# A change to a kernel

A Trainium2 kernel in Tile for eight cores. Each change is traced through the code before it is run; then its result is given, and at the end why.

## The inputs

From the reference program:

~~~python
D_MODEL = 1024
BATCH = 1
SEQ = 512
DEPTH = 1
MLA_HEADS = 8
MLA_NOPE = 64
MLA_ROPE = 32
MLA_V = 64
MLA_QK = MLA_NOPE + MLA_ROPE
MLA_Q_RANK = 384
MLA_KV_RANK = 256
ROPE_THETA = 10000.0
NSA_HEADS = 8
NSA_KV_HEADS = 2
NSA_GROUP = NSA_HEADS // NSA_KV_HEADS
NSA_HEAD_DIM = 64
N_BRANCH = 3
CMP_BLOCK = 32
CMP_STRIDE = 16
CMP_HIDDEN = 128
SEL_BLOCK = 64
SEL_TOP_N = 16
WINDOW = 512
FORCE_SCORE = 1e4
REL_BUCKETS = 32
REL_MAX_DIST = 128
D_FF = 4 * D_MODEL
Q_BLOCK = 128
SEL_Q_BLOCK = 64
EPS = 1e-6
MLA_OUT = MLA_HEADS * MLA_V
NSA_OUT = NSA_HEADS * NSA_HEAD_DIM
MIX_WIDTH = MLA_OUT + NSA_OUT
IN_SPLIT_SIZES = (MLA_Q_RANK, MLA_KV_RANK, MLA_ROPE, NSA_HEADS * NSA_HEAD_DIM,
                  2 * N_BRANCH * NSA_KV_HEADS * NSA_HEAD_DIM, N_BRANCH * NSA_HEADS)
D_IN = sum(IN_SPLIT_SIZES)
kernel_name = "hymba_mla_nsa_hybrid_block"
_drawn_inputs = setup_float32
def setup_float32(seed: int = 0) -> dict:
    key = jax.random.key(0)
    ks = jax.random.split(key, 21)
    L = DEPTH
    def nrm(k, shape, scale):
        return jax.random.normal(k, shape, jnp.float32) * scale
    def gain(k, shape):
        return 1.0 + 0.01 * jax.random.normal(k, shape, jnp.float32)
    return {
        "x": nrm(ks[0], (BATCH, SEQ, D_MODEL), 1.0),
        "ln1_g": gain(ks[1], (L, D_MODEL)),
        "w_in": nrm(ks[2], (L, D_MODEL, D_IN), D_MODEL ** -0.5),
        "mla_cq_norm_g": gain(ks[3], (L, MLA_Q_RANK)),
        "mla_ckv_norm_g": gain(ks[4], (L, MLA_KV_RANK)),
        "mla_w_uq": nrm(ks[5], (L, MLA_Q_RANK, MLA_HEADS * MLA_QK), MLA_Q_RANK ** -0.5),
        "mla_w_ukv": nrm(ks[6], (L, MLA_KV_RANK, MLA_HEADS * (MLA_NOPE + MLA_V)), MLA_KV_RANK ** -0.5),
        "mla_q_gain": gain(ks[7], (L, MLA_QK)),
        "mla_k_gain": gain(ks[8], (L, MLA_QK)),
        "nsa_q_gain": gain(ks[9], (L, NSA_HEAD_DIM)),
        "nsa_k_gain": gain(ks[10], (L, N_BRANCH, NSA_HEAD_DIM)),
        "nsa_cmp_pe": nrm(ks[11], (L, 2, CMP_BLOCK, NSA_HEAD_DIM), 0.1),
        "nsa_cmp_w1": nrm(ks[12], (L, 2, CMP_BLOCK * NSA_HEAD_DIM, CMP_HIDDEN), (CMP_BLOCK * NSA_HEAD_DIM) ** -0.5),
        "nsa_cmp_w2": nrm(ks[13], (L, 2, CMP_HIDDEN, NSA_HEAD_DIM), CMP_HIDDEN ** -0.5),
        "rel_bias": nrm(ks[14], (REL_BUCKETS, NSA_HEADS), 0.5),
        "grp_norm_mla": gain(ks[15], (L, MLA_OUT)),
        "grp_norm_nsa": gain(ks[16], (L, NSA_OUT)),
        "w_o": nrm(ks[17], (L, MIX_WIDTH, D_MODEL), MIX_WIDTH ** -0.5),
        "ln2_g": gain(ks[18], (L, D_MODEL)),
        "w_up": nrm(ks[19], (L, D_MODEL, D_FF), D_MODEL ** -0.5),
        "w_down": nrm(ks[20], (L, D_FF, D_MODEL), D_FF ** -0.5),
    }
def setup_float32(seed=0):
    import zlib
    import numpy as np
    out = dict(_drawn_inputs(seed))
    spreads = {}
    factors = {'ln1_g': 4.749,
     'mla_cq_norm_g': 8.0,
     'mla_ckv_norm_g': 7.623,
     'mla_q_gain': 8.0,
     'mla_k_gain': 8.0,
     'nsa_q_gain': 8.0,
     'nsa_k_gain': 8.0,
     'grp_norm_mla': 8.0,
     'grp_norm_nsa': 8.0,
     'ln2_g': 7.643}
    for name, (base, spread) in spreads.items():
        noise = np.random.default_rng([zlib.crc32(name.encode()), seed]).standard_normal(out[name].shape)
        drawn = base * np.exp(spread * noise) if base else spread * noise
        out[name] = __import__('jax').numpy.asarray(drawn.astype(out[name].dtype))
    for name, factor in factors.items():
        out[name] = (out[name] * factor).astype(out[name].dtype)
    return out
def setup_inputs():
    return {k: jnp.asarray(v).astype(jnp.bfloat16) for k, v in setup_float32(0).items()}
~~~

## The kernel

This version passes the check below. Parts that the changes do not touch are left out, as marked.

~~~python
import math
import ml_dtypes
import numpy as np
import concourse.bass as bass
from concourse import mybir
BF = mybir.dt.bfloat16
F16 = mybir.dt.float16
F32 = mybir.dt.float32
ACT = mybir.ActivationFunctionType
OP = mybir.AluOpType
AX = mybir.AxisListType
EPS = 1e-6
GROUPS = [list(range(8))]
RANKS = ("core_a", "core_b", "hbm")
L = 1024
NEG = -1e30
def input_shard_spec():
    return {
        "mla_w_uq": (None, None, RANKS),
        "mla_w_ukv": (None, None, RANKS),
        "rel_bias": (None, RANKS),
        "w_up": (None, None, "hbm"),
        "w_down": (None, "hbm", None),
        "nsa_cmp_w1": (None, None, ("core_b", "hbm"), None),
        "nsa_cmp_pe": (None, None, ("core_b", "hbm"), None),
    }
def _bucket(n):
    n = np.maximum(n, 0)
    large = 16 + (
        np.log(np.maximum(n, 1).astype(np.float32) / np.float32(16))
        / np.float32(math.log(8.0))
        * np.float32(16)
    ).astype(np.int32)
    return np.where(n < 16, n, np.minimum(large, 31))
# ... lines 35 to 62 left out
class Plan:
    HOP = {"P": 0.22, "V": 0.15, "S": 0.15, "G": 0.2, "D": 0.1}
    def __init__(self, nc):
        self.ops, self.tiles, self.decls = [], {}, {}
        self.wr, self.rd, self.users = {}, {}, {}
    def decl(self, name, make, f32):
        assert name not in self.decls, name
        self.decls[name] = (make, f32)
    def op(self, engs, cost, fn, r, w, at=0.0, lag=0.0, prio=0):
        if not isinstance(cost, tuple):
            cost = (cost,)
        i = len(self.ops)
        deps = set()
        r, w = r.split(), w.split()
        after = {self.wr[n[1:]] for n in r if n[0] == "~"}
        r = [n for n in r if n[0] != "~"]
        for n in r:
            assert n in self.wr, n
            deps.add(self.wr[n])
        for n in w:
            if n in self.wr:
                deps.add(self.wr[n])
            deps.update(self.rd.get(n, ()))
        slots = [n for n in dict.fromkeys(r + w) if n[0] in "@#"]
        for n in slots:
            self.users.setdefault(n, []).append(i)
        new = [n for n in w if n[0] in "@#" and n not in self.wr]
        for n in w:
            self.wr[n], self.rd[n] = i, []
        for n in r:
            self.rd.setdefault(n, []).append(i)
        deps |= after
        deps.discard(i)
        self.ops.append(dict(e=engs, c=dict(zip(engs, cost)), f=fn, d=deps, s=slots, new=new, at=at, lag=lag, a=after, prio=prio))
    def order(self, caps, seed):
        ops = self.ops
        N = len(ops)
        succ = [[] for _ in ops]
        for i, o in enumerate(ops):
            for d in o["d"]:
                succ[d].append(i)
        tail = [0.0] * N
        for i in range(N - 1, -1, -1):
            o = ops[i]
            tail[i] = min(o["c"].values()) + o["lag"] + max([tail[j] + 0.15 - (o["lag"] if i in ops[j]["a"] else 0.0) for j in succ[i]], default=0.0)
        rng = np.random.default_rng(seed)
        scale = 1 + 0.1 * (seed % 4) * rng.random(N)
        tail = [tail[i] * scale[i] + 1000 * ops[i]["prio"] for i in range(N)]
        free = dict(P=11.5, V=11.8, S=11.5, G=18.8, D=18.5)
        end, eng = [None] * N, [None] * N
        ring = {p: [] for p in caps}
        busy = {}
        order, work = [], []
        left = set(range(N))
        slot = {}
        while left:
            cand = {}
            for i in left:
                o = ops[i]
                if any(end[d] is None for d in o["d"]):
                    continue
                t0 = o["at"]
                ts = 0.0
                for n in o["new"]:
                    p = n.split(".")[0]
                    k = len(ring[p]) - caps[p]
                    if k >= 0:
                        us = self.users[ring[p][k]]
                        if any(end[u] is None for u in us):
                            t0 = None
                            break
                        ts = max(ts, max(end[u] for u in us) + 0.2)
                if t0 is None:
                    continue
                slot[i] = ts
                t0 = max(t0, ts)
                best = []
                for e in o["e"]:
                    t = max(t0, free[e])
                    for d in o["d"]:
                        hop = (0.07 if e == "V" else 0.0) if eng[d] == e else self.HOP[eng[d]]
                        t = max(t, end[d] + (0.0 if d in o["a"] else ops[d]["lag"] + hop))
                    if e != "P":
                        for n in o["s"]:
# ... lines 147 to 202 left out
def kernel(tc, ins, outs):
    nc = tc.nc
    V, S, G, P, D = nc.vector, nc.scalar, nc.gpsimd, nc.tensor, nc.sync
    S.preload_act_table_set("natural_log_exp_and_others")
    ET = mybir.EngineType
    with tc.sbuf_pool(name="sb", bufs=1) as sb, tc.sbuf_pool(name="rot", bufs=2) as rot, tc.psum_pool(
        name="ps", bufs=4
    ) as ps, tc.psum_pool(name="pd", bufs=2) as pd, tc.manual_schedule(
        engines={ET.PE, ET.Activation, ET.DVE, ET.Pool, ET.SP}
    ):
        _body(nc, tc, ins, outs[0], V, S, G, P, D, sb, rot, ps, pd)
def _body(nc, tc, ins, out, V, S, G, P, D, sb, rot, ps, pd):
    c_bf, c_oh, c_rope = _consts()
    d_bf, d_oh, d_rope = nc.inline_tensor(c_bf, "cbf"), nc.inline_tensor(c_oh, "coh"), nc.inline_tensor(c_rope, "crope")
    bias_dram = nc.dram_tensor("bias_scratch", [128, L], BF)
    def t_(shape, dt, name, tag=None):
        return sb.tile(shape, dt, name=name, tag=tag or name)
    def bank(shape, dt=F32):
        return ps.tile(shape, dt, name="bank", tag="bank")
    def duo(shape, dt=F32):
        return pd.tile(shape, dt, name="duo", tag="duo")
    def rr(shape, dt, tag, bufs=2):
        return rot.tile(shape, dt, name=tag, tag=tag, bufs=bufs)
    SD, GD, DD = S.dma_start, G.dma_start, D.dma_start
# ... lines 227 to 235 left out
    w2 = t_([128, 2, 64], BF, "w2")
# ... lines 237 to 241 left out
    wn = t_([128, 8, 472], F16, "wn")
    wn_r = wn[:].bitcast(BF)
    V.memset(rb[:], NEG)
    V.memset(gv[:], 1.0)
    SD(out=idt[:], in_=d_bf[:, 0:128])
    SD(out=gv1[:], in_=ins["ln1_g"][0].rearrange("(k p) -> k p", p=128))
    for t in range(4):
        DD(out=x[:, t], in_=xv[:, t])
    spid = D.partition_id()
    DD(out=wl_r, in_=w_in[:, :, bass.ds(spid * 84, 84)])
    g64 = (spid // 4) * 64
    def load_kv(col, br, s):
        DD(out=wn_r[:, :, col : col + 64], in_=w_in[:, :, bass.ds(g64 + (1184 + br * 256 + s * 128), 64)])
    DD(out=wn_r[:, :, 0:64], in_=w_in[:, :, bass.ds(spid * 64 + 672, 64)])
    load_kv(64, 1, 0)
    load_kv(128, 2, 0)
    wq_r = t_([84, 5, 96], BF, "wq_r")
    wkv_r = t_([84, 4, 192], BF, "wkv_r")
    uq, ukv = ins["mla_w_uq"][0], ins["mla_w_ukv"][0]
    V.memset(wq_r[:], 0.0)
    V.memset(wkv_r[:], 0.0)
    DD(out=oh[:], in_=d_oh[:])
    DD(out=rb[0:32], in_=ins["rel_bias"][:, :])
    DD(out=wkv_r[48:84, 0, 0:128], in_=ukv[0:36])
    DD(out=wkv_r[:, 1:3, 0:128], in_=ukv[36:204].rearrange("(s p) c -> p s c", p=84))
    DD(out=wkv_r[0:52, 3, 0:128], in_=ukv[204:256])
    DD(out=wkv_r[52:84, 3, 128:192], in_=d_bf[0:32, 272:336])
    DD(out=wq_r[:, 0:4], in_=uq[0:336].rearrange("(s p) c -> p s c", p=84))
    DD(out=wq_r[0:48, 4], in_=uq[336:384])
    load_kv(344, 0, 0)
    load_kv(408, 0, 1)
    cq, ckv = ins["mla_cq_norm_g"], ins["mla_ckv_norm_g"]
    GD(out=gv[32:36, 0:84], in_=cq[0, 0:336].rearrange("(k p) -> k p", p=84))
    GD(out=gv[36:37, 0:48], in_=cq[0:1, 336:384])
    GD(out=gv[36:37, 48:84], in_=ckv[0:1, 0:36])
    GD(out=gv[37:39, 0:84], in_=ckv[0, 36:204].rearrange("(k p) -> k p", p=84))
    GD(out=gv[39:40, 0:52], in_=ckv[0:1, 204:256])
    GD(out=gv[24:25, :].rearrange("o (a d) -> o a d", a=2), in_=ins["nsa_q_gain"][0:1, :].unsqueeze(1).to_broadcast([1, 2, 64]))
    GD(out=gv[25:26, :], in_=ins["nsa_k_gain"][0:1, 1:3, :].rearrange("a b d -> a (b d)"))
    GD(out=gv[26:27, 0:64], in_=ins["nsa_k_gain"][0, 0:1, :])
    GD(out=gv[8:16], in_=ins["ln2_g"][0].rearrange("(k p) -> k p", p=128))
    GD(out=pe_r[:], in_=ins["nsa_cmp_pe"][0].rearrange("s j d -> j s d"))
    for i, n in enumerate(("mla_q_gain", "mla_k_gain")):
        GD(out=gb[:, i], in_=ins[n][0:1, :].to_broadcast([128, 96]))
    GD(out=rope[:], in_=d_rope[:])
    GD(out=cb[:], in_=d_bf[:, 128:464])
    gpid = G.partition_id()
    gvo = t_([1, 128], BF, "gvo")
    GD(out=gvo[:, 0:64], in_=ins["grp_norm_mla"][0:1, bass.ds(gpid * 64, 64)])
    GD(out=gvo[:, 64:128], in_=ins["grp_norm_nsa"][0:1, bass.ds(gpid * 64, 64)])
    idb = idt[:]
    tri = cb[:, 0:128]
# ... lines 294 to 320 left out
    V.tensor_copy(idf[:], idb)
    def rstd(dst, src, scale):
        n = src.shape[0]
        S.activation(dst, src, ACT.Ln, bias=epst[:n, :], scale=scale)
        S.activation(dst, dst, ACT.Exp, scale=-0.5)
    def fill(dst, n):
        for i in range(n):
            P.matmul(dst, wz[:, 0:128], wz[:, 0 : dst.shape[-1]], start=True, stop=True, skip_group_check=True)
    pl = Plan(nc)
    T = pl.tiles
    st = {}
    op = pl.op
    def B(name, shape, dt=F32):
        pl.decl("@b." + name, lambda: bank(shape, dt), dt == F32)
    def DU(name, shape, dt=F32):
        pl.decl("@d." + name, lambda: duo(shape, dt), dt == F32)
    def RR(name, pool, shape, dt):
        pl.decl("#" + pool + "." + name, lambda: rr(shape, dt, pool, 2), False)
    def pe(n, cols):
        return n * max(cols, 64) / 1950 + 0.02
    def cp(e, o, i):
        S.copy(o, i) if e == "S" else (V if e == "V" else G).tensor_copy(o, i)
    def sc(e, o, i, f):
        if e == "S":
            S.activation(o, i, ACT.Copy, scale=f)
        else:
            (V if e == "V" else G).tensor_scalar(o, i, f, None, op0=OP.mult)
    def sqr(e, o, i):
        if e == "S":
            S.activation(o, i, ACT.Square)
        else:
            (V if e == "V" else G).tensor_tensor(out=o, in0=i, in1=i, op=OP.mult)
    def tt(e, o, a, b, f):
        (V if e == "V" else G).tensor_tensor(out=o, in0=a, in1=b, op=f)
# ... lines 355 to 388 left out
            def f(e, u=u, n=n):
                for k in range(4):
                    P.transpose(T["@b." + n][:, k], x[:, t, 128 * (4 * u + k) : 128 * (4 * u + k) + 128], idb)
# ... lines 392 to 401 left out
        def f(e):
            for k in range(8):
                xk = xT[:, k, tk(t)]
                P.matmul(T["@b.g%d" % t][:], xk, xk, start=k == 0, stop=k == 7)
# ... lines 406 to 415 left out
    def stat(t):
        op("S", 1.15, lambda e: S.activation(junk[:], x[:, t], ACT.Square, accum_out=ss1[:, t : t + 1]), "", "ss%d" % t, at=(11.6, 12.5)[t])
        op("VG", (0.2, 0.4), lambda e: sc(e, dgf[:, t], idf[:], ss1[:, t : t + 1]), "ss%d" % t, "dg%d" % t)
    for t in range(2):
        stat(t)
    for t in range(2, 4):
        gram(t)
    def gain(w, name, a, b, at, costs, engs="VSG", r=""):
        wr = w[:].bitcast(BF)
        for k in range(8):
            op(engs, costs, lambda e, k=k: sc(e, w[:, k, a:b], wr[:, k, a:b], gt1[:, k : k + 1]), r + " gt1", "%s%d" % (name, k), at=at)
    gain(wl, "wl", 0, 84, 15.7, (0.16, 0.26), "VS")
    wl8 = " ".join("wl%d" % k for k in range(8))
    XT = lambda t: "xT%d0 xT%d1 " % (t, t)
# ... lines 430 to 433 left out
            def f(e=None, t=t, u=u, h=h):
                for k in range(8):
                    P.matmul(T["@d.l%d" % h][:, u], wl[:, k], xT[:, k, tk(t)], start=k == 0, stop=k == 7)
# ... lines 437 to 439 left out
        def f(e=None, h=h):
            for u in range(2):
                P.matmul(T["@b.sb%d" % h][:, u], onesf[:], dgf[:, 2 * h + u], start=True, stop=True)
# ... lines 443 to 460 left out
    op("V", 0.14, lambda e: V.tensor_copy(rbb[:], rb[:].to_broadcast([33, 128])), "", "rbb", at=18.6)
    for i in range(2):
# ... lines 463 to 469 left out
        )
        op("SV", (0.48, 0.6), lambda e, i=i: cp(e, bfull[:, 512 * i : 512 * i + 512], T["@b.bf%d" % i][:]), "@b.bf%d" % i, "bf%d" % i)
    bt = t_([128, 256], BF, "bt")
    bc = t_([31, 512], BF, "bc")
# ... lines 474 to 476 left out
    b4 = lambda ap, n: ap.unsqueeze(1).to_broadcast([128, 4, n])
    op("G", 0.35, lambda e: G.tensor_scalar(gsc[:, 0], gb[:, 0], 96**-0.5, None, op0=OP.mult), "", "gs0", at=17.0)
    op("G", 0.2, lambda e: G.tensor_copy(gsc[:, 1], gb[:, 1]), "", "gs1", at=17.0)
    for i in range(2):
        o = 128 * i
        for c, a, b, ra, ga in ((0.35, 0, 64, None, 0), (0.41, 64, 96, 0, 64), (0.28, 96, 112, 32, 80), (0.28, 112, 128, 48, 64)):
            def f(e, i=i, o=o, a=a, b=b, ra=ra, ga=ga):
                dst = tab[:, :, o + a : o + b]
                src = b4(gsc[:, i, ga : ga + b - a], b - a)
                if ra is None:
                    G.tensor_copy(dst, src)
                else:
                    G.tensor_tensor(out=dst, in0=rope[:, :, ra : ra + b - a], in1=src, op=OP.mult)
            op("G", c, f, "gs%d" % i, "tb%d%d" % (i, a))
    TB = " ".join("tb%d%d" % (i, a) for i in range(2) for a in (0, 64, 96, 112))
    def lat_in(e):
        st["c1"] = tc.collective(replica_groups=GROUPS, shared_outs=[lat[:]], sems=1)
        st["c"] = st["c1"].__enter__()
    def lat_go(e):
        st["c"].remote_dma_broadcast_einops(lat[:], lat_s[:], remote_sem=st["c"].sems[0], repeat="R p f -> S p R f")
        G.memset(w1[0:1, 0, 0:1], 0.0)
    def lat_wait(e):
        st["c"].wait_inc(st["c"].sems[0], 16, acquire=[lat[:]])
        st["c1"].__exit__(None, None, None)
    w1 = t_([128, 8, 128], BF, "w1")
    op("G", 0.2, lat_in, "", "c_in")
    op("G", 0.1, lat_go, "ls0 ls1 c_in", "LAT gate1", lag=2.6)
    op("G", 0.1, lat_wait, "LAT", "lat")
    xo = t_([128, 1024], BF, "xo")
    wo = t_([128, 8, 1024], BF, "wo")
    def dma(name, cost, lag, r, *list_):
        op("D", cost, lambda e: [DD(out=o(), in_=i()) for o, i in list_], r, name, lag=lag)
    wnc = lambda a, b: (lambda: wn_r[:, :, a:b])
    wic = lambda br: (lambda: w_in[:, :, bass.ds(g64 + (1184 + br * 256 + 128), 64)])
    dma("BW", 0.7, 2.0, "bf0 bf1", (lambda: bias_dram[:, :], lambda: bfull[:]))
    dma(
        "WV",
        2.0,
        2.8,
        "gate1 ~BW",
        (wnc(192, 256), wic(1)),
        (wnc(256, 320), wic(2)),
        (wnc(320, 344), lambda: w_in[:, :, 1952:1976]),
    )
    dma(
        "BT",
        1.4,
        2.5,
        "BW ~WV",
        (lambda: bt[:], lambda: bass.AP(bias_dram, 512, [[L - 1, 128], [1, 256]])),
        (lambda: bc[:], lambda: bass.AP(bias_dram, 481, [[L - 16, 31], [1, 512]])),
    )
    w1s = lambda s: (lambda: w1[64 * s : 64 * s + 64], lambda: ins["nsa_cmp_w1"][0, s].rearrange("(j d) h -> d j h", d=64))
    dma("W1", 1.2, 2.5, "~BT", w1s(0), w1s(1))
    dma("W2", 0.6, 2.2, "~W1", (lambda: w2[:], lambda: ins["nsa_cmp_w2"][0].rearrange("s h d -> h s d")))
    dma("XO", 0.6, 2.2, "~W2", (lambda: xo[:], lambda: ins["x"][0, bass.ds((spid // 2) * 128, 128), :]))
    wos = lambda h, c: (
        lambda: wo[64 * h : 64 * h + 64, :, 512 * c : 512 * c + 512],
        lambda: ins["w_o"][0, 512 * h : 512 * h + 512, 512 * c : 512 * c + 512].rearrange("(h p) c -> p h c", p=64),
    )
    dma("WOa", 1.2, 3.5, "~XO", wos(0, 0), wos(1, 0))
    gt = t_([128, 40], F32, "gt")
    qs = t_([128, 1], F32, "qs")
    s1q = t_([128, 4], F32, "s1q")
    gto = t_([128, 1], F32, "gto")
    peT = t_([128, 8], F16, "peT")
    B("gv", [128, 40], BF)
    B("gvo", [128, 1], BF)
    B("pe", [128, 8], BF)
    op("P", 0.06, lambda e: P.transpose(T["@b.gv"][:], gv[:], idb[:40, :40]), "", "@b.gv", at=18.0, prio=1)
    op("VS", (0.12, 0.25), lambda e: cp(e, gt[:], T["@b.gv"][:]), "@b.gv", "gt", prio=1)
    op("P", 0.06, lambda e: P.transpose(T["@b.gvo"][:], gvo[:], idb[:1, :1]), "", "@b.gvo", at=21.6, prio=1)
    op("VS", (0.07, 0.2), lambda e: cp(e, gto[:], T["@b.gvo"][:]), "@b.gvo", "gto", prio=1)
    op("P", 0.06, lambda e: P.transpose(T["@b.pe"][:], pe_r[:].rearrange("j s d -> j (s d)"), idb[:8, :8]), "", "@b.pe", at=19.5, prio=1)
    op("VS", (0.07, 0.2), lambda e: cp(e, peT[:], T["@b.pe"][:]), "@b.pe", "peT", prio=1)
    op("V", 0.08, lambda e: V.tensor_tensor(out=s1q[:], in0=s1[:], in1=s1[:], op=OP.mult), "s1", "s1q")
    op("V", 0.07, lambda e: V.tensor_scalar(qs[:], gt[:, 24:25], 0.125, None, op0=OP.mult), "gt", "qs")
    nsq = t_([128, 4, 3, 64], BF, "nsq", "sq")
    nf = t_([128, 4, 3], F32, "nf")
    nh = t_([128, 4, 256], F16, "nh")
    gain(wn, "wq", 0, 192, 17.7, (0.18, 0.35), "VS")
    wq8 = " ".join("wq%d" % k for k in range(8))
    for h in range(2):
# ... lines 560 to 563 left out
            def f(e, t=2 * h + u, u=u, pq=pq):
                for k in range(8):
                    P.matmul(T[pq][:, u], xT[:, k, tk(t)], wn[:, k, 0:192], start=k == 0, stop=k == 7)
# ... lines 567 to 575 left out
    def nfm(e, f):
        V.tensor_tensor(out=nf[:], in0=nf[:], in1=f[:].unsqueeze(2).to_broadcast([128, 4, 3]), op=OP.mult)
# ... lines 578 to 581 left out
        def f(e, t=t):
            V.tensor_tensor(
                out=nh[:, t, 64:256].rearrange("p (c d) -> p c d", c=3),
                in0=T["@b.q%d" % (t // 2)][:, t % 2].rearrange("p (c d) -> p c d", c=3),
                in1=nf[:, t].unsqueeze(2).to_broadcast([128, 3, 64]),
                op=OP.mult,
            )
# ... lines 589 to 606 left out
    MW = " ".join("mw%d" % j for j in range(6))
# ... lines 608 to 612 left out
    E = t_([128, 4, 256], F32, "E")
# ... lines 614 to 619 left out
            def f(e, t=2 * h + u, u=u, pm=pm):
                for s in range(5):
                    P.matmul(T[pm][:, u, 0:128], lat[:, s, tk(t)], wq[:, s], start=s == 0, stop=s == 4)
                for s in range(4):
                    P.matmul(T[pm][:, u, 128:320], lat[:, 4 + s, tk(t)], wkv[:, s], start=s == 0, stop=s == 3)
            op("P", pe(5, 128) + pe(4, 192), f, "lat " + MW, pm)
        for u in range(2):
            def f(e, t=2 * h + u, u=u, pm=pm):
                for s in range(8):
                    P.matmul(T[pm][:, u, 320:322], lsq[:, s, tk(t)], latm[:, s], start=s == 0, stop=s == 7)
# ... lines 630 to 652 left out
    def f(e):
        for t in range(4):
            P.transpose(T["@b.nq"][:, tk(t)], nh[:, t, 0:128], idh[:])
    op("P", pe(4, 128), f, "nhd nh0 nh1 nh2 nh3", "@b.nq")
    def f(e):
        for t in range(4):
            P.transpose(T["@b.nk"][:, tk(t)], nh[:, t, 128:256], idh[:])
# ... lines 660 to 663 left out
    gi = t_([128, 4, 3], F32, "gi")
# ... lines 665 to 687 left out
        def f(e, i=i, n=n):
            for t in range(4):
                P.transpose(T["@b." + n][:, tk(t)], qkh[:, t, 96 * i : 96 * i + 96], idh[:])
# ... lines 691 to 693 left out
    tx = t_([128, 31, 8], F16, "tx")
# ... lines 695 to 698 left out
    def f(e):
        for k in range(8):
            xk = xT[:, k].rearrange("p (c j) -> p c j", j=16)[:, :, bass.ds((st["ppid"] % 2) * 8, 8)]
            P.matmul(T["@b.kc"][:], wn[:, k, 344:472], xk, start=k == 0, stop=k == 7)
    op("P", pe(8, 256), f, "".join(XT(t) for t in range(4)) + wc8 + " ppid", "@b.kc")
    op(
        "V",
        0.36,
        lambda e: tt(
# ... lines 708 to 710 left out
            s1bc[:].rearrange("p (c j) -> p c j", j=16)[:, :, bass.ds((vpid % 2) * 8, 8)],
            OP.mult,
        ),
        "@b.kc bc0 bc1",
        "kcT",
    )
    def f(e):
        G.tensor_tensor(
            out=tx[:],
            in0=kcT[:, bass.ds((gpid % 4) // 2 * 8, 248)].rearrange("p (c j) -> p c j", j=8),
            in1=peT[:].unsqueeze(1).to_broadcast([128, 31, 8]),
            op=OP.add,
        )
    op("G", 0.9, f, "kcT peT", "tx")
    for s in range(2):
        B("h%d" % s, [128, 31])
    def f(e):
        for j in range(8):
            for s in range(2):
                P.matmul(
                    T["@b.h%d" % s][:], w1[64 * s : 64 * s + 64, j], tx[64 * s : 64 * s + 64, :, j], start=j == 0, stop=j == 7
                )
    op("P", pe(16, 64), f, "tx W1", "@b.h0 @b.h1")
    for s in range(2):
        op("SV", (0.1, 0.07), lambda e, s=s: cp(e, hp[:, 31 * s : 31 * s + 31], T["@b.h%d" % s][:]), "@b.h%d" % s, "hp%d" % s)
    wu0, wu1, wu2 = t_([128, 4, 1024], BF, "wu0"), t_([128, 4, 1024], BF, "wu1"), t_([128, 8, 1024], BF, "wu2")
    wd = t_([128, 16, 1024], BF, "wd")
    wuv = ins["w_up"][0].rearrange("(k p) c -> p k c", p=128)
    wdv = ins["w_down"][0].rearrange("(k p) c -> p k c", p=128)
    def hall_in(e):
        st["h1"] = tc.collective(replica_groups=GROUPS, shared_outs=[hall[:]], sems=1)
        st["h"] = st["h1"].__enter__()
    def hall_go(e):
        st["h"].remote_dma_broadcast_einops(hall[:], hp[:], remote_sem=st["h"].sems[0], repeat="R p f -> S p R f")
        G.memset(wo[0:1, 0, 512:513], 0.0)
    def hall_wait(e):
        st["h"].wait_inc(st["h"].sems[0], 16, acquire=[hall[:]])
        st["h1"].__exit__(None, None, None)
    def wu_load(a, b):
        for j in range(a, b):
            h, i = j // 4, j % 4
            dst = wu2[:, 2 * i : 2 * i + 2] if h else (wu1 if i > 1 else wu0)[:, 2 * i % 4 : 2 * i % 4 + 2]
            DD(out=dst, in_=wuv[:, 2 * i : 2 * i + 2, 1024 * h : 1024 * h + 1024])
    def wu_at(k, v):
        b = 128 * (v % 8)
        return wu2[:, k, b : b + 128] if v > 7 else (wu1 if k > 3 else wu0)[:, k % 4, b : b + 128]
    op("G", 0.2, hall_in, "lat", "h_in")
    op("G", 0.1, hall_go, "hp0 hp1 h_in", "HALL gate2", lag=1.3)
    dma("WOb", 0.8, 4.5, "gate2 ~WOa", wos(0, 1), wos(1, 1))
    op("D", 3.2, lambda e: wu_load(0, 8), "~WOb", "WU", lag=14.0)
    op("G", 0.1, hall_wait, "HALL", "hall")
    gl = t_([128, 4, 24], F32, "gl")
# ... lines 763 to 768 left out
            def f(e, t=2 * h + u, u=u, pv=pv):
                for k in range(8):
                    P.matmul(T[pv][:, u], xT[:, k, tk(t)], wn[:, k, 192:344], start=k == 0, stop=k == 7)
# ... lines 772 to 783 left out
    def f(e):
        G.tensor_copy(
            gate[:].rearrange("p t b -> p (t b)"),
            gl[:].rearrange("p t (b h) -> p (t b) h", h=8)[:, :, bass.ds(gpid, 1)].rearrange("p a b -> p (a b)"),
        )
    op("G", 0.3, f, "gle", "gate")
    op("V", 0.08, lambda e: V.tensor_scalar(gi[:], gate[:], 1e30, 1.0, op0=OP.min, op1=OP.add), "gate", "gi")
# ... lines 791 to 804 left out
    op("V", 0.1, lambda e: V.tensor_scalar(se[:], se[:], 1e30, 1.0, op0=OP.min, op1=OP.add), "se0", "se1")
    op("V", 0.47, lambda e: V.reciprocal(se[:], se[:]), "se1", "se2")
    op("VG", (0.14, 0.25), lambda e: tt(e, hid[:], hs4[:], se[:], OP.mult), "se2 hs4", "hid")
    B("ck", [31, 2, 64])
    def f(e):
        for s in range(2):
            P.matmul(T["@b.ck"][:, s], hid[:, 31 * s : 31 * s + 31], w2[:, s], start=True, stop=True)
    op("P", pe(2, 64), f, "hid W2", "@b.ck")
    def f(e):
        S.activation(kj[:], T["@b.ck"][:, 0], ACT.Square, accum_out=kss[:])
        rstd(kss[:], kss[:], 1.0 / 64)
    op("S", 0.55, f, "@b.ck", "kss")
    op("VS", (0.14, 0.25), lambda e: cp(e, vc[:, 0:64], T["@b.ck"][:, 1]), "@b.ck", "vc")
    op("VS", (0.2, 0.25), lambda e: sc(e, kch[:], T["@b.ck"][:, 0], kss[:]), "@b.ck kss", "kch")
    B("ckt", [64, 32], F16)
    op("P", 0.06, lambda e: P.transpose(T["@b.ckt"][:, 0:31], kch[:], idh[:31, :31]), "kch", "@b.ckt")
    op("VS", (0.15, 0.25), lambda e: sc(e, kc[0:64], T["@b.ckt"][:, 0:31], gt[0:64, 26:27]), "@b.ckt gt", "kc")
    ocat = t_([128, 4, 128], F16, "ocat")
    oacc = t_([128, 4, 64], F32, "oacc")
    snd = t_([128, 8, 66], F32, "snd")
    rcv = t_([128, 8, 66], F32, "rcv")
    snd_h, rcv_h = snd[:].bitcast(F16), rcv[:].bitcast(F16)
    def scores(p, t, q, kT, bias):
        n = t + 1
        tok = slice(128 * t, 128 * t + 128)
        kw = dict(skip_group_check=True)
        if bias:
            P.matmul(p[:, tok], bt[:, 0:128], idb, start=True, stop=False, **kw)
            if t >= 1:
                P.matmul(p[:, 128 * (t - 1) : 128 * t], bt[:, 128:256], idb, start=False, stop=False, **kw)
            if t >= 2:
                P.matmul(p[:, 0 : 128 * (t - 1)], idb, bfar[:, 0 : 128 * (t - 1)], start=False, stop=False, **kw)
        else:
            P.matmul(p[:, tok], idb, tri, start=True, stop=False, **kw)
        P.matmul(p[:, 0 : 128 * n], q, kT[:, 0 : 128 * n], start=False, stop=True, **kw)
    def nsa(t):
        n = t + 1
        I = "n%d" % t
        m, z, c = t_([128, 2], F32, "m" + I), t_([128, 2], F32, "z" + I), t_([128, 2], F32, "c" + I)
        DU(I, [128, 2, 512])
        RR(I, "e2", [128, 2, 512], F16)
        RR(I, "pt2", [128, 2, 4, 128], F16)
        B(I + "t", [128, 2, 4, 128], F16)
        B(I + "o", [128, 2, 64])
        ps_, e_, pt_, pT, po = "@d." + I, "#e2." + I, "#pt2." + I, "@b." + I + "t", "@b." + I + "o"
        def f(e):
            for i, q in enumerate((nqlo, nqhi)):
                scores(T[ps_][:, i], t, q[:, tk(t)], nkT, True)
        op("P", 2 * (pe(1, 128 * n) * 2 + 0.05), f, "nql nqh nkT BT", ps_ + " " + e_)
        op(
            "V",
            0.07 + 0.267 * n,
            lambda e: V.tensor_reduce(m[:], T[ps_][:, :, 0 : 128 * n], axis=AX.X, op=OP.max, negate=True),
            ps_,
            "m" + I,
        )
        def f(e):
            for i in range(2):
                S.activation(
                    T[e_][:, i, 0 : 128 * n],
                    T[ps_][:, i, 0 : 128 * n],
                    ACT.Exp,
                    bias=m[:, i : i + 1],
                    accum_out=z[:, i : i + 1],
                )
        op("S", 2 * (0.24 + 0.107 * n), f, ps_ + " m" + I, e_ + " z" + I)
        def f(e):
            for i in range(2):
                for j in range(n):
                    P.transpose(T[pT][:, i, j], T[e_][:, i, 128 * j : 128 * j + 128], idh[:])
        op("P", pe(2 * n, 128), f, e_, pT + " " + pt_)
        op("VS", (0.07 + 0.133 * n, 0.12 + 0.213 * n), lambda e: cp(e, T[pt_][:, :, 0:n], T[pT][:, :, 0:n]), pT, pt_)
        def f(e):
            V.scalar_tensor_tensor(c[:], z[:], 1e-30, gi[:, t, 1:3], op0=OP.max, op1=OP.mult)
            V.reciprocal(c[:], c[:])
        op("V", 0.3, f, "z" + I + " gi", "c" + I)
        def f(e):
            for i in range(2):
                for j in range(n):
                    P.matmul(T[po][:, i], T[pt_][:, i, j], vsw[:, i, j, 0:64], start=j == 0, stop=j == n - 1)
        op("P", pe(2 * n, 64), f, pt_ + " c" + I + "".join(" vs%d" % j for j in range(n)), po)
        op("SV", (0.2, 0.13), lambda e: sc(e, oacc[:, t], T[po][:, 0], c[:, 0:1]), po + " c" + I, "oa%d" % t)
        op(
            "V",
            0.2,
            lambda e: V.scalar_tensor_tensor(oacc[:, t], T[po][:, 1], c[:, 1:2], oacc[:, t], op0=OP.mult, op1=OP.add),
            po + " oa%d" % t,
            "ob%d" % t,
        )
    def mla(t):
        n = t + 1
        I = "m%d" % t
        m, z, c = t_([128, 1], F32, "m" + I), t_([128, 1], F32, "z" + I), t_([128, 1], F32, "c" + I)
        B("s" + I, [128, 512])
        RR(I, "e1", [128, 512], F16)
        RR(I, "pt1", [128, 4, 128], F16)
        DU(I + "t", [128, 4, 128], F16)
        B(I + "o", [128, 64])
        ps_, e_, pt_, pT, po = "@b.s" + I, "#e1." + I, "#pt1." + I, "@d." + I + "t", "@b." + I + "o"
        op("P", pe(1, 128 * n) + 0.06, lambda e: scores(T[ps_], t, mT[:, 0, tk(t)], mT[:, 1], False), "mT0 mT1", ps_ + " " + e_)
        op(
            "V",
            0.07 + 0.133 * n,
            lambda e: V.tensor_reduce(m[:], T[ps_][:, 0 : 128 * n], axis=AX.X, op=OP.max, negate=True),
            ps_,
            "m" + I,
        )
        op(
            "S",
            0.24 + 0.107 * n,
            lambda e: S.activation(T[e_][:, 0 : 128 * n], T[ps_][:, 0 : 128 * n], ACT.Exp, bias=m[:], accum_out=z[:]),
            ps_ + " m" + I,
            e_ + " z" + I,
        )
        def f(e):
            for j in range(n):
                P.transpose(T[pT][:, j], T[e_][:, 128 * j : 128 * j + 128], idh[:])
        op("P", pe(n, 128), f, e_, pT + " " + pt_)
        op("VS", (0.07 + 0.067 * n, 0.1 + 0.107 * n), lambda e: cp(e, T[pt_][:, 0:n], T[pT][:, 0:n]), pT, pt_)
        def f(e):
            V.tensor_scalar(c[:], z[:], 1e-30, None, op0=OP.max)
            V.reciprocal(c[:], c[:])
        op("V", 0.3, f, "z" + I, "c" + I)
        def f(e):
            for j in range(n):
                P.matmul(T[po][:], T[pt_][:, j], vm[:, j, 0:64], start=j == 0, stop=j == n - 1)
        op("P", pe(n, 64), f, pt_ + "".join(" vm%d" % j for j in range(n)), po)
        op("SV", (0.2, 0.13), lambda e: sc(e, ocat[:, t, 0:64], T[po][:], c[:]), po + " c" + I, "oc%d" % t)
    for t in (3, 2, 1, 0):
        nsa(t)
    for t in (3, 2, 1, 0):
        mla(t)
    mc = t_([128, 4], F32, "mc")
    scs = t_([128, 4, 31], F32, "sc")
    ec = t_([128, 4, 31], F16, "ec")
    pcT = t_([31, 512], F16, "pcT")
    cf = t_([128, 4], F32, "cf")
    B("cs", [128, 4, 32])
    B("ct", [31, 4, 128], F16)
    B("co", [128, 4, 65])
    def f(e):
        for t in range(4):
            P.matmul(T["@b.cs"][:, t, 0:31], nqlo[:, tk(t)], kc[:], start=True, stop=False)
            P.matmul(T["@b.cs"][:, t, 0:31], bc[:, tk(t)], idb[:31, :31], start=False, stop=True)
    op("P", pe(8, 64), f, "kc nql BT", "@b.cs")
    op("V", 0.2, lambda e: V.tensor_reduce(mc[:], T["@b.cs"][:, :, 0:31], axis=AX.X, op=OP.max), "@b.cs", "mc0")
    op("V", 0.1, lambda e: V.tensor_scalar(mc[:], mc[:], -1e29, None, op0=OP.max), "mc0", "mc")
    op("V", 0.2, lambda e: tt(e, scs[:], T["@b.cs"][:, :, 0:31], mc[:].unsqueeze(2).to_broadcast([128, 4, 31]), OP.subtract), "@b.cs mc", "scs")
    op("S", 0.2, lambda e: S.activation(ec[:], scs[:], ACT.Exp), "scs", "ec")
    def f(e):
        for t in range(4):
            P.transpose(T["@b.ct"][:, t], ec[:, t], idh[:])
    op("P", pe(4, 128), f, "ec", "@b.ct")
    op("SV", (0.48, 0.34), lambda e: cp(e, pcT[:], T["@b.ct"][:].rearrange("p t q -> p (t q)")), "@b.ct", "pcT")
    def f(e):
        for t in range(4):
            P.matmul(T["@b.co"][:, t], pcT[:, tk(t)], vc[:], start=True, stop=True)
    op("P", pe(4, 65), f, "pcT vc gi", "@b.co")
    def f(e):
        V.scalar_tensor_tensor(cf[:], T["@b.co"][:, :, 64], 1e-30, gi[:, :, 0], op0=OP.max, op1=OP.mult)
        V.reciprocal(cf[:], cf[:])
    op("V", 0.3, f, "@b.co gi", "cf")
    oc = t_([128, 4, 64], F32, "oc")
    for t in range(4):
        op("SV", (0.2, 0.13), lambda e, t=t: sc(e, oc[:, t], T["@b.co"][:, t, 0:64], cf[:, t : t + 1]), "@b.co cf", "ocm%d" % t)
    for t in range(4):
# ... lines 971 to 980 left out
        for a in range(2):
            def f(e, t=t, a=a):
                o, i = snd[:, 2 * t, 64 + a : 65 + a], ocat[:, t, 64 * a : 64 * a + 64]
                if e == "S":
                    S.activation(rr([128, 64], F32, "jka")[:], i, ACT.Square, accum_out=o)
                else:
                    V.tensor_tensor_reduce(rr([128, 64], F32, "jkb")[:], i, i, 1.0, 0.0, OP.mult, OP.add, o)
            op("VS", (0.2, 0.34), f, ("on%d" if a else "oc%d") % t, "sa%d%d" % (t, a))
        op("GV", (0.15, 0.07), lambda e, t=t: cp(e, snd[:, 2 * t + 1, 64:66], snd[:, 2 * t, 64:66]), "sa%d0 sa%d1" % (t, t), "sb%d" % t)
    def a2a_in(e):
        st["a1"] = tc.collective(replica_groups=GROUPS, shared_outs=[rcv[:]], sems=1)
        st["a"] = st["a1"].__enter__()
    def a2a_go(e):
        st["a"].remote_dma_broadcast_einops(rcv[:], snd[:], remote_sem=st["a"].sems[0], rearrange="R p S f -> S p R f")
        G.memset(wd[0:1, 0, 0:1], 0.0)
    def a2a_wait(e):
        st["a"].wait_inc(st["a"].sems[0], 16, acquire=[rcv[:]])
        st["a1"].__exit__(None, None, None)
    def wd_load(a, b):
        for j in range(a, b):
            h, i = j // 4, j % 4
            DD(
                out=wd[:, 4 * i : 4 * i + 4, 512 * h : 512 * h + 512],
                in_=wdv[:, 4 * i : 4 * i + 4, 512 * h : 512 * h + 512],
            )
    op("G", 0.2, a2a_in, "hall", "a_in")
    op("G", 0.1, a2a_go, " ".join("sn%d sb%d" % (t, t) for t in range(4)) + " a_in", "RCV gate3", lag=1.0)
    op("D", 1.6, lambda e: wd_load(0, 4), "gate3 ~WU", "WD1", lag=8.0)
    op("D", 1.6, lambda e: wd_load(4, 8), "~WD1", "WD2", lag=12.7)
    op("G", 0.1, a2a_wait, "RCV", "rcv")
    so = t_([128, 2], F32, "so")
    op("V", 0.1, lambda e: V.reduce_sum(so[:], rcv[:, :, 64:66].rearrange("p r a -> p a r"), axis=AX.X), "rcv", "so0")
    op("S", 0.35, lambda e: rstd(so[:], so[:], 1.0 / 512), "so0", "so")
    xx = t_([128, 2, 1024], F32, "xx", "b")
    x1, xh = xx[:, 0], xx[:, 1]
    x1h = t_([128, 1024], BF, "x1h", "x1h")
    ss2 = t_([128, 4], F32, "ss2")
    x1T = t_([128, 8, 128], BF, "x1T", "s1bc")
    s2 = t_([128, 1], F32, "s2")
    for c in range(4):
        if c == 2:
            B("wo2a", [128, 512])
            B("wo2b", [128, 512])
            pa = pb = "@b.wo2a"
            pb = "@b.wo2b"
            po = pa + " " + pb
        else:
            DU("wo%d" % c, [128, 2, 512])
            pa = pb = po = "@d.wo%d" % c
        cs = slice(256 * c, 256 * c + 256)
        def half_of(i, pa=pa, pb=pb):
            return T[pa][:, i] if pa == pb else T[pb if i else pa][:]
        def f(e, half_of=half_of, cs=cs):
            for h in range(8):
                for i in range(2):
                    P.matmul(
                        half_of(i)[:, 0:256],
                        rcv_h[64 * i : 64 * i + 64, h, 0:128],
                        wo[64 * i : 64 * i + 64, h, cs],
                        start=h == 0,
                        stop=h == 7,
                    )
        op("P", pe(8, 256), f, "rcv WOa" + (" WOb" if c > 1 else ""), po)
        op(
            "V",
            0.42,
            lambda e, g=half_of, cs=cs: V.scalar_tensor_tensor(xh[:, cs], g(0)[:, 0:256], so[:, 0:1], xo[:, cs], op0=OP.mult, op1=OP.add),
            pa + " so XO",
            "u%d" % c,
        )
        op(
            "V",
            0.42,
            lambda e, g=half_of, cs=cs: V.scalar_tensor_tensor(x1[:, cs], g(1)[:, 0:256], so[:, 1:2], xh[:, cs], op0=OP.mult, op1=OP.add),
            pb + " so u%d" % c,
            "x1%d" % c,
        )
        op("SV", (0.38, 0.2), lambda e, cs=cs: cp(e, x1h[:, cs], x1[:, cs]), "x1%d" % c, "xb%d" % c)
        def f(e, c=c, g=half_of):
            q = g(0)[:, 256:384].bitcast(BF)
            for k in range(2):
                P.transpose(q[:, 128 * k : 128 * k + 128], x1h[:, 256 * c + 128 * k : 256 * c + 128 * k + 128], idb)
        op("P", pe(2, 128), f, "xb%d" % c, pa)
        for k in range(2):
            op(
                "VS",
                (0.19, 0.25),
                lambda e, c=c, k=k, g=half_of: sc(
                    e,
                    x1T[:, 2 * c + k],
                    g(0)[:, 256:384].bitcast(BF)[:, 128 * k : 128 * k + 128],
                    gt[:, 8 + 2 * c + k : 9 + 2 * c + k],
                ),
                pa + " gt",
                "xk%d" % (2 * c + k),
            )
        op(
            "S",
            0.5,
            lambda e, c=c, cs=cs: S.activation(junk[:, cs], x1h[:, cs], ACT.Square, accum_out=ss2[:, c : c + 1]),
            "xb%d" % c,
            "sx%d" % c,
        )
        op("GS", (0.75, 0.41), lambda e, cs=cs: sc(e, xh[:, cs], x1[:, cs], half[:]), "x1%d" % c, "xh%d u%d" % (c, c))
    op("V", 0.1, lambda e: V.reduce_sum(s2[:], ss2[:], axis=AX.X), "sx0 sx1 sx2 sx3", "s20")
    def f(e):
        S.activation(s2[:], s2[:], ACT.Ln, bias=epst[:], scale=1.0 / 1024)
        S.activation(s2[:], s2[:], ACT.Exp, scale=-1.0)
    op("S", 0.35, f, "s20", "s2")
    hT = t_([128, 16, 128], BF, "hT", "c")
    for b in range(4):
        B("u%d" % b, [128, 4, 128])
    for c in range(4):
        for b in range(4):
            def f(e, b=b, c=c):
                for k in (2 * c, 2 * c + 1):
                    for i in range(4):
                        v = 4 * b + i
                        P.matmul(
                            T["@b.u%d" % b][:, i],
                            wu_at(k, v),
                            x1T[:, k],
                            start=k == 0 and i == 0,
                            stop=k == 7,
                            skip_group_check=True,
                        )
            op("P", pe(8, 128), f, "xk%d xk%d WU" % (2 * c, 2 * c + 1), "@b.u%d up%d" % (b, b))
    for b in range(4):
        for u in range(2):
            rl = "#rl.%d%d" % (b, u)
            RR("%d%d" % (b, u), "rl", [128, 2, 128], F32)
            def f(e, b=b, u=u, rl=rl):
                i = T["@b.u%d" % b][:, 2 * u : 2 * u + 2]
                if e == "S":
                    S.activation(T[rl][:], i, ACT.Relu)
                else:
                    V.tensor_scalar(T[rl][:], i, 0.0, None, op0=OP.max)
            op("SV", (0.41, 0.34), f, "@b.u%d" % b, rl)
            op("VG", (0.34, 0.8), lambda e, b=b, u=u, rl=rl: sqr(e, hT[:, 4 * b + 2 * u : 4 * b + 2 * u + 2], T[rl][:]), rl, "hT%d%d" % (b, u))
    ys = t_([128, 1024], BF, "ys")
    ye = t_([128, 8, 1024], BF, "ye", "wu2")
    yo = t_([128, 4, 1024], BF, "yo", "a")
    cuts = [0, 256, 512, 832, 1024]
    ov = out[0].rearrange("(g p) d -> p g d", p=128)
    prev = ""
    def y_in(e):
        st["y1"] = tc.collective(replica_groups=GROUPS, shared_outs=[ye[:]], sems=4)
        st["y"] = st["y1"].__enter__()
    op("G", 0.2, y_in, "up0 up1 up2 up3 rcv", "y_in")
    for c in range(4):
        cs = slice(cuts[c], cuts[c + 1])
        w = cuts[c + 1] - cuts[c]
        pd_ = "@d.y%d" % c
        DU("y%d" % c, [128, 512])
        for q in range(4):
            def f(e, c=c, q=q, cs=cs, w=w, pd_=pd_):
                for v in range(4 * q, 4 * q + 4):
                    P.matmul(T[pd_][:, 0:w], hT[:, v], wd[:, v, cs], start=v == 0, stop=v == 15)
            op("P", pe(4, w), f, "WD1 %shT%d0 hT%d1" % ("WD2 " if cuts[c + 1] > 512 else "", q, q) + prev, pd_)
        prev = " " + pd_
        op(
            "V",
            0.14 + w / 960,
            lambda e, cs=cs, w=w, pd_=pd_: V.scalar_tensor_tensor(ys[:, cs], T[pd_][:, 0:w], s2[:], xh[:, cs], op0=OP.mult, op1=OP.add),
            pd_ + " s2 xh0 xh1 xh2 xh3",
            "ys%d" % c,
        )
        def f(e, c=c, cs=cs):
            st["y"].remote_dma_broadcast_einops(
                ye[:, :, cs], ys[:, cs], remote_sem=st["y"].sems[c], repeat="R p f -> S p R f"
            )
# ... lines 1152 to 1157 left out
        V.tensor_tensor(out=yo[:, :, cs], in0=y2[:, :, 0], in1=y2[:, :, 1], op=OP.add)
        D.dma_start(out=ov[:, :, cs], in_=yo[:, :, cs])
    st["y1"].__exit__(None, None, None)
~~~

## The check

Each version is built for the chip and then run in the instruction-level simulator with its race detector on. The run must end, and the outputs must be finite and agree with the reference within bounds. A version can fail by a data race, a semaphore race, a deadlock, NaN or inf, wrong values, a read of memory that it has not written, or a refusal by the build. The simulator fills memory that was never written with NaN and refuses most reads of bytes that still belong to an earlier tile. Tile gives a tile its slot at its first write; tiles of one tag take their slots in the order in which the code first writes them, while other ready work may be reordered; a deadlock over slots is found when the kernel is built. The race detector takes semaphore waits and drains, with what follows from them, as order. Queue order serves between TensorE's matmuls and transposes, except in the row-tile case below; on another engine it does not order a compute instruction's write after an earlier compute instruction's read, whatever the distance. It also counts as data races, when nothing orders them, two engines on one PSUM bank and 32-partition quadrant, reads included; two matmuls from different row tiles of one tiling mode into one bank and quadrant; and two Pool instructions in which different Q7 cores both read or both write the same 16 partitions, the cores being counted from each operand's start partition. A wait on an engine's compute instruction covers its earlier compute instructions. Most reads of SBUF or PSUM bytes last written under another tensor's name are refused, padding included.

## Change 1, to the kernel above

~~~diff
--- before.py
+++ after.py
@@ -108,7 +108,7 @@
         rng = np.random.default_rng(seed)
         scale = 1 + 0.1 * (seed % 4) * rng.random(N)
         tail = [tail[i] * scale[i] + 1000 * ops[i]["prio"] for i in range(N)]
-        free = dict(P=11.5, V=11.8, S=11.5, G=18.8, D=18.5)
+        free = dict(P=11.5, V=11.8, S=11.5, G=18.8, D=19.8)
         end, eng = [None] * N, [None] * N
         ring = {p: [] for p in caps}
         busy = {}
@@ -270,6 +270,9 @@
     DD(out=wq_r[0:48, 4], in_=uq[336:384])
     load_kv(344, 0, 0)
     load_kv(408, 0, 1)
+    w1 = t_([128, 8, 128], BF, "w1")
+    for s in range(2):
+        DD(out=w1[64 * s : 64 * s + 64], in_=ins["nsa_cmp_w1"][0, s].rearrange("(j d) h -> d j h", d=64))
     cq, ckv = ins["mla_cq_norm_g"], ins["mla_ckv_norm_g"]
     GD(out=gv[32:36, 0:84], in_=cq[0, 0:336].rearrange("(k p) -> k p", p=84))
     GD(out=gv[36:37, 0:48], in_=cq[0:1, 336:384])
@@ -494,11 +497,10 @@
         st["c"] = st["c1"].__enter__()
     def lat_go(e):
         st["c"].remote_dma_broadcast_einops(lat[:], lat_s[:], remote_sem=st["c"].sems[0], repeat="R p f -> S p R f")
-        G.memset(w1[0:1, 0, 0:1], 0.0)
+        G.memset(wn_r[0:1, 0, 192:193], 0.0)
     def lat_wait(e):
         st["c"].wait_inc(st["c"].sems[0], 16, acquire=[lat[:]])
         st["c1"].__exit__(None, None, None)
-    w1 = t_([128, 8, 128], BF, "w1")
     op("G", 0.2, lat_in, "", "c_in")
     op("G", 0.1, lat_go, "ls0 ls1 c_in", "LAT gate1", lag=2.6)
     op("G", 0.1, lat_wait, "LAT", "lat")
@@ -526,9 +528,7 @@
         (lambda: bt[:], lambda: bass.AP(bias_dram, 512, [[L - 1, 128], [1, 256]])),
         (lambda: bc[:], lambda: bass.AP(bias_dram, 481, [[L - 16, 31], [1, 512]])),
     )
-    w1s = lambda s: (lambda: w1[64 * s : 64 * s + 64], lambda: ins["nsa_cmp_w1"][0, s].rearrange("(j d) h -> d j h", d=64))
-    dma("W1", 1.2, 2.5, "~BT", w1s(0), w1s(1))
-    dma("W2", 0.6, 2.2, "~W1", (lambda: w2[:], lambda: ins["nsa_cmp_w2"][0].rearrange("s h d -> h s d")))
+    dma("W2", 0.6, 2.2, "~BT", (lambda: w2[:], lambda: ins["nsa_cmp_w2"][0].rearrange("s h d -> h s d")))
     dma("XO", 0.6, 2.2, "~W2", (lambda: xo[:], lambda: ins["x"][0, bass.ds((spid // 2) * 128, 128), :]))
     wos = lambda h, c: (
         lambda: wo[64 * h : 64 * h + 64, :, 512 * c : 512 * c + 512],
@@ -730,7 +730,7 @@
                 P.matmul(
                     T["@b.h%d" % s][:], w1[64 * s : 64 * s + 64, j], tx[64 * s : 64 * s + 64, :, j], start=j == 0, stop=j == 7
                 )
-    op("P", pe(16, 64), f, "tx W1", "@b.h0 @b.h1")
+    op("P", pe(16, 64), f, "tx", "@b.h0 @b.h1", at=23.2)
     for s in range(2):
         op("SV", (0.1, 0.07), lambda e, s=s: cp(e, hp[:, 31 * s : 31 * s + 31], T["@b.h%d" % s][:]), "@b.h%d" % s, "hp%d" % s)
     wu0, wu1, wu2 = t_([128, 4, 1024], BF, "wu0"), t_([128, 4, 1024], BF, "wu1"), t_([128, 8, 1024], BF, "wu2")
@@ -875,9 +875,10 @@
         op("P", pe(2 * n, 128), f, e_, pT + " " + pt_)
         op("VS", (0.07 + 0.133 * n, 0.12 + 0.213 * n), lambda e: cp(e, T[pt_][:, :, 0:n], T[pT][:, :, 0:n]), pT, pt_)
         def f(e):
-            V.scalar_tensor_tensor(c[:], z[:], 1e-30, gi[:, t, 1:3], op0=OP.max, op1=OP.mult)
-            V.reciprocal(c[:], c[:])
-        op("V", 0.3, f, "z" + I + " gi", "c" + I)
+            n = V if e == "V" else G
+            n.scalar_tensor_tensor(c[:], z[:], 1e-30, gi[:, t, 1:3], op0=OP.max, op1=OP.mult)
+            n.reciprocal(c[:], c[:])
+        op("VG", (0.3, 0.4), f, "z" + I + " gi", "c" + I)
         def f(e):
             for i in range(2):
                 for j in range(n):
@@ -922,9 +923,10 @@
         op("P", pe(n, 128), f, e_, pT + " " + pt_)
         op("VS", (0.07 + 0.067 * n, 0.1 + 0.107 * n), lambda e: cp(e, T[pt_][:, 0:n], T[pT][:, 0:n]), pT, pt_)
         def f(e):
-            V.tensor_scalar(c[:], z[:], 1e-30, None, op0=OP.max)
-            V.reciprocal(c[:], c[:])
-        op("V", 0.3, f, "z" + I, "c" + I)
+            n = V if e == "V" else G
+            n.tensor_scalar(c[:], z[:], 1e-30, None, op0=OP.max)
+            n.reciprocal(c[:], c[:])
+        op("VG", (0.3, 0.4), f, "z" + I, "c" + I)
         def f(e):
             for j in range(n):
                 P.matmul(T[po][:], T[pt_][:, j], vm[:, j, 0:64], start=j == 0, stop=j == n - 1)
@@ -1018,11 +1020,10 @@
     x1T = t_([128, 8, 128], BF, "x1T", "s1bc")
     s2 = t_([128, 1], F32, "s2")
     for c in range(4):
-        if c == 2:
-            B("wo2a", [128, 512])
-            B("wo2b", [128, 512])
-            pa = pb = "@b.wo2a"
-            pb = "@b.wo2b"
+        if c > 1:
+            pa, pb = "@b.wo%da" % c, "@b.wo%db" % c
+            B(pa[3:], [128, 512])
+            B(pb[3:], [128, 512])
             po = pa + " " + pb
         else:
             DU("wo%d" % c, [128, 2, 512])
@@ -1088,8 +1089,9 @@
         S.activation(s2[:], s2[:], ACT.Exp, scale=-1.0)
     op("S", 0.35, f, "s20", "s2")
     hT = t_([128, 16, 128], BF, "hT", "c")
+    ua = ["@d.u0", "@d.u1", "@b.u2", "@b.u3"]
     for b in range(4):
-        B("u%d" % b, [128, 4, 128])
+        (B if b > 1 else DU)("u%d" % b, [128, 4, 128])
     for c in range(4):
         for b in range(4):
             def f(e, b=b, c=c):
@@ -1097,25 +1099,25 @@
                     for i in range(4):
                         v = 4 * b + i
                         P.matmul(
-                            T["@b.u%d" % b][:, i],
+                            T[ua[b]][:, i],
                             wu_at(k, v),
                             x1T[:, k],
                             start=k == 0 and i == 0,
                             stop=k == 7,
                             skip_group_check=True,
                         )
-            op("P", pe(8, 128), f, "xk%d xk%d WU" % (2 * c, 2 * c + 1), "@b.u%d up%d" % (b, b))
+            op("P", pe(8, 128), f, "xk%d xk%d WU" % (2 * c, 2 * c + 1), ua[b] + " up%d" % b)
     for b in range(4):
         for u in range(2):
             rl = "#rl.%d%d" % (b, u)
             RR("%d%d" % (b, u), "rl", [128, 2, 128], F32)
             def f(e, b=b, u=u, rl=rl):
-                i = T["@b.u%d" % b][:, 2 * u : 2 * u + 2]
+                i = T[ua[b]][:, 2 * u : 2 * u + 2]
                 if e == "S":
                     S.activation(T[rl][:], i, ACT.Relu)
                 else:
                     V.tensor_scalar(T[rl][:], i, 0.0, None, op0=OP.max)
-            op("SV", (0.41, 0.34), f, "@b.u%d" % b, rl)
+            op("SV", (0.41, 0.34), f, ua[b], rl)
             op("VG", (0.34, 0.8), lambda e, b=b, u=u, rl=rl: sqr(e, hT[:, 4 * b + 2 * u : 4 * b + 2 * u + 2], T[rl][:]), rl, "hT%d%d" % (b, u))
     ys = t_([128, 1024], BF, "ys")
     ye = t_([128, 8, 1024], BF, "ye", "wu2")
~~~

### Trace

1. Hunks in order.
 - `free` for D goes from 18.5 to 19.8, a number inside `Plan.order`.
 - `w1` is created early and filled by two `DD` calls.
 - The `lat_go` memset moves from `w1[0:1, 0, 0:1]` to `wn_r[0:1, 0, 192:193]`, and the later `w1` tile is removed.
 - The planned op `W1` is removed and `W2` now follows `~BT`.
 - The hidden-layer matmul loses its `W1` name and gains `at=23.2`.
 - The `c` ops of `nsa` and `mla` may run on G.
 - `wo3` moves from tag `duo` to two `bank` tiles.
 - `u0` and `u1` move from `bank` to `duo`, through the list `ua`.

2. `free`, `at` and costs feed only the planner's clock. They can change the emitted order but not what an instruction touches. Part of `order` and `run` is left out, so the exact emitted order is not visible.

3. Early `w1`: who fills it, and are all bytes covered? For s=0 the DMA writes partitions 0..63, for s=1 partitions 64..127. The input has 2048 rows split four ways by `("core_b", "hbm")`, so 512 rows become `(j d)` with j=8, d=64. The source is [64, 8, 128], which matches `w1[64 * s : 64 * s + 64]`. The tile is the same [128, 8, 128] BF under the same tag, so no SBUF is added.

4. Does dropping `W1` from `"tx W1"` drop the wait? The planner name decides only placement. The matmul still names `w1[64 * s : 64 * s + 64, j]`, and that read follows the two DMAs in traced order, so Tile puts a full DMA wait on it. The Trainium skill, "DMA: Bandwidth & Descriptors", states that data has landed only at the full increment of 16, and that is what a generated wait uses. An early `at` could cost time only. Dangling names: the printed users of `W1` were the matmul and `~W1` in `W2`, and both are edited. `~BT` finds `BT`, declared just above, so `self.wr[n[1:]]` succeeds.

5. The new memset target: can it clobber live data? `wn_r` columns are loaded as 0:64, 64:128, 128:192 and 344:472 early, while 192:344 comes only in `WV`. Column 192 is therefore unfilled when `lat_go` runs. `gain(wn, "wq", 0, 192, ...)` and the matmul on `wn[:, k, 0:192]` stop at column 191. `WV` carries `gate1`, so it is emitted after `lat_go`; its first piece `wnc(192, 256)` overwrites the element. That is a Pool write followed by a DMA write to the same bytes of one tile, which Tile orders with a semaphore. The reader `wn[:, k, 192:344]` thus gets the DMA's data. An SBUF bf16 memset on Pool is ordinary. The element is not left at zero, because `WV` cannot be placed ahead of `gate1`.

6. Can this gate form a cycle? The memset depends only on earlier accesses of `wn`, and the broadcast is issued before it in the same function. `WV` waits on the memset; nothing in `lat_go` waits on `WV`. All cores share one program order, so `lat_wait` finds every peer's send already issued in its Pool queue. The chain runs one way.

7. `c` on Pool. Operands: `z` [128,2] F32 written by ScalarE `accum_out`, `gi[:, t, 1:3]` F32 in SBUF, `c` F32 in SBUF. None is in PSUM, which the Trainium skill's "PSUM — Partial Sum Buffer" page bars to GpSimd. In `mla` the operands are `z` and `c`, SBUF too. Values: `max(z, 1e-30)` times `gi` of at least 1, then a reciprocal, so no zero appears.

8. The two Pool instructions are dependent: `reciprocal` reads `c` just written. The Trainium skill's "GPSIMD Engine Reference" page warns that consecutive Pool instructions do not order different Q7 cores. Here every operand starts at partition 0 and spans 128, so core k handles 16k..16k+15 both times, and Tile traces the RAW and WAW on `c` anyway. Later readers, `sc(e, oacc[:, t], ...)` and the V `scalar_tensor_tensor`, name `c` and get waits. Whether the builder accepts `scalar_tensor_tensor` and `reciprocal` on Pool is not stated by the Trainium skill; the printed kernel uses only simpler Pool ops. This stays as a residual risk, present if the planner picks G.

9. `wo2`/`wo3` strings. For c=2, `pa = "@b.wo2a"` and `pa[3:]` is `wo2a`, so `B` declares `@b.wo2a` again correctly; c=3 gives `@b.wo3a` and `@b.wo3b`. `half_of` captures `pa`, `pb` as defaults, so i=0 gives the a bank and i=1 the b bank. Each tile is [128, 512] F32, 2 KiB, one bank. Columns 0:256 hold sums; `[:, 256:384].bitcast(BF)` gives 256 bf16 columns for two transposes.

10. Row tiles: i=0 uses partitions 0:64 and i=1 uses 64:128, hence different row tiles. They write separate banks, a and b, so no PSUM collision between them. The transposes write `pa` after op `u3` has read it, because the planner adds readers of `pa` and Tile tracks the bank.

11. `u0`, `u1` in `duo`: [128, 4, 128] F32 is 2 KiB, the first bank of a 4 KiB slot. `start=k == 0 and i == 0` clears that bank's bits once; i=1..3 find clear bits and overwrite, and k=1..7 add. No other group shares the bank. The relu reads `T[ua[b]]`, with `b` bound by default and `ua` never rebound.

12. Slot question for `bank`, 4 slots: the tiles are `wo2a`, `wo2b`, `wo3a`, `wo3b`, `u2`, `u3`. If `u2` were first written before `wo2`, then `wo3b` would be four tiles after `u2`, whose last matmuls need `xk6 xk7` from `wo3`: a cycle if `wo3b` had to wait for the slot of `u2`. Is that order reachable? `wo0`..`wo3` become ready together at `rcv`, about 1.07 each on PE: starts near 0, 1.07, 2.1, 3.2. `u` with c=0 needs `xk0 xk1`, after two V ops of 0.42, a copy, transposes and a scale, so about 3.3 or later with hops. `wo3` is then already placed. `WU` also follows `~WOb`, so the weights of `wo2`/`wo3` come first. In that order `u2` and `u3` take slots of the `wo2` and `wo3` tiles, whose users do not depend on `u`. Even the order wo2a, wo2b, u2, u3, wo3a works. This does not close on a line, only on planned times.

13. `duo`, 2 slots: `wo0`, `wo1`, `u0`, `u1`, `y0`..`y3`. `u0` waits for users of `wo0`, `u1` for those of `wo1`; `y0` waits for relus of `u0`, `y1` for those of `u1`, none needing `y`. `y3` takes the slot of `y1` after `ys1`. No cycle appears.

14. `ye` shares the slot of `wu2`; `y_in` still names `up0 up1 up2 up3`, and the edited op still writes `up%d`. The release to peers therefore still follows the last `wu2` read.

15. Forecast: nothing certain was found. Remaining risks are the Pool `scalar_tensor_tensor` and `reciprocal` (step 8), then the slot order of step 12. The riskiest new access is the `wn_r` memset, closed by `"gate1 ~BW"` on `WV`. The version is expected to pass.

Verdict before the run: it passes the check (chance of passing: 77 in 100).

### Result

The version was refused by the build.

~~~text
ValueError: I-872: Engine Pool is invalid for TensorScalarPtr instruction. Must be DVE. A scalar_tensor_tensor runs only on the Vector engine (DVE), and the compiler refuses the program. Use nc.vector.scalar_tensor_tensor
~~~

## Trying a fix

Step 8 left this open. The refused instruction is `n.scalar_tensor_tensor` in `nsa` with `n` equal to `G`; the message allows only DVE. `n.reciprocal`, in `nsa` and `mla`, has no Pool form either, so both `"VG"` lines are faults and return to `"V"`.

~~~diff
--- before.py
+++ after.py
@@ -876,8 +876,7 @@
         op("VS", (0.07 + 0.133 * n, 0.12 + 0.213 * n), lambda e: cp(e, T[pt_][:, :, 0:n], T[pT][:, :, 0:n]), pT, pt_)
         def f(e):
-            n = V if e == "V" else G
-            n.scalar_tensor_tensor(c[:], z[:], 1e-30, gi[:, t, 1:3], op0=OP.max, op1=OP.mult)
-            n.reciprocal(c[:], c[:])
-        op("VG", (0.3, 0.4), f, "z" + I + " gi", "c" + I)
+            V.scalar_tensor_tensor(c[:], z[:], 1e-30, gi[:, t, 1:3], op0=OP.max, op1=OP.mult)
+            V.reciprocal(c[:], c[:])
+        op("V", 0.3, f, "z" + I + " gi", "c" + I)
         def f(e):
             for i in range(2):
@@ -924,8 +923,7 @@
         op("VS", (0.07 + 0.067 * n, 0.1 + 0.107 * n), lambda e: cp(e, T[pt_][:, 0:n], T[pT][:, 0:n]), pT, pt_)
         def f(e):
-            n = V if e == "V" else G
-            n.tensor_scalar(c[:], z[:], 1e-30, None, op0=OP.max)
-            n.reciprocal(c[:], c[:])
-        op("VG", (0.3, 0.4), f, "z" + I, "c" + I)
+            V.tensor_scalar(c[:], z[:], 1e-30, None, op0=OP.max)
+            V.reciprocal(c[:], c[:])
+        op("V", 0.3, f, "z" + I, "c" + I)
         def f(e):
             for j in range(n):
~~~

Both `c` computations now run on `V` with the instructions of the passing kernel, so the build has no Pool form of them to refuse. The early `w1`, the `wn_r` gate and the moved PSUM tiles stay. The engine choice feeds the planner, so the order changes and the slots of step 12 rest on planned times. A race that the refusal hid is also possible; both weigh less than the cure. Chance of passing: 82 in 100.

The patched version passed the check.

The run confirms that the build accepts the version with both `c` ops back on `V`; it was not run on a chip. The patch cures the fault and gives up the Pool choice in `nsa` and `mla`. The message names only `scalar_tensor_tensor`. No printed run tests `reciprocal` on Pool, nor the `mla` hunk alone, so the statements above that `reciprocal` has no Pool form and that both `"VG"` lines are faults are supported only for the `nsa` line. In `nsa`, the `max` and `mult` might have stayed on Pool as `tensor_scalar` and `tensor_tensor`; no printed run tests that.

## Why change 1 failed

The deciding rule comes from the build's message: this instruction exists only for the Vector engine, wherever its operands lie. Before the change the engine list of the `nsa` op was `"V"`, so `Plan.order` had no other engine to give it. With `"VG"` at least one of the four `nsa` ops was emitted on Pool; which `t` is not shown.

On a chip. The build refuses this version, so no program exists and nothing reaches a chip.

The trace in hindsight. Step 7 checked memory and values only: SBUF operands, no PSUM, no zero. Step 8 then left the acceptance of `scalar_tensor_tensor` and `reciprocal` on Pool as "a residual risk", which step 15 listed first yet outvoted with a pass. The printed code gave a hint, though not proof: every other printed `scalar_tensor_tensor` and `reciprocal` is called on `V`, while the helpers offering G (`cp`, `sc`, `sqr`, `tt`) use only `tensor_copy`, `tensor_scalar` and `tensor_tensor` there.

Step 12 left out where `u3` falls: with `u2` first written before `wo2`, `wo3b` is the tile four after `u2` only where `u3` is not first written between the two; in the order u2, u3, wo2a, wo2b, wo3a that tile is `wo3a`. It closed only on planned times; the patched version keeps those `bank` and `duo` lines and passes. Step 2 left out that the planner's clock also chooses the engine, in `for e in o["e"]`, which is how the call could reach Pool. Step 6 is wrong that `lat_wait` finds every peer's send already issued: this `wait_inc` holds no engine, this core's later accesses of `lat` wait for the count, and a peer may send after that point.

To carry over. When a change lets an op move from the Vector engine to Pool, check each instruction in it for being allowed on Pool, separately from where its operands lie; `scalar_tensor_tensor` is Vector only.
